# A change to a kernel

A Trainium2 kernel in Tile. Each change is traced through the code before it is run; then its result is given, and at the end why.

## The reference

~~~python
import numpy as np
def setup_inputs():
    batch, n_heads, seq, head_dim = 8, 12, 1024, 64
    return {
        "attn_weights": np.random.randn(batch, n_heads, seq, seq).astype(np.float32),
        "v": np.random.randn(batch, n_heads, seq, head_dim).astype(np.float32),
    }
def reference(attn_weights: np.ndarray, v: np.ndarray) -> np.ndarray:
    return np.einsum('bhqs,bhsd->bhqd', attn_weights, v).astype(np.float32)
import numpy as _np_drawn
_drawn = setup_inputs
def setup_inputs():
    _np_drawn.random.seed(5946337)
    return _drawn()
~~~

## The kernel

This version passes the check below.

~~~python
from contextlib import ExitStack
import concourse.bass as bass
import concourse.tile as tile
from concourse import bass_utils, mybir
from concourse.bass import ds, ts
from concourse._compat import with_exitstack
@with_exitstack
def kernel_body(
    ctx: ExitStack,
    tc: tile.TileContext,
    attn_weights: bass.AP,
    v: bass.AP,
    out: bass.AP,
):
    nc = tc.nc
    fp32 = mybir.dt.float32
    bf16 = mybir.dt.bfloat16
    PE, DVE, ACT = (getattr(mybir.EngineType, x) for x in ("PE", "DVE", "Activation"))
    B, H, Q, S = attn_weights.shape
    D = v.shape[-1]
    NH = B * H
    P = 128
    VH = 4
    VP = P // VH
    G = Q // VP // 2
    GH = G // 2
    HP = P // 2
    KW = S // (2 * P)
    SB = S // P
    VB = S // VP // SB
    NV = NH // VH
    NU = 2 * NV
    BURST = 8
    HELD_FROM = NV - 8
    BY_SYNC = NV - 4
    RING = 5
    NO = 2 * RING
    HALVED = (0, NU - 2, NU - 1)
    def slot(q):
        return q % NO
    attn_q = attn_weights.rearrange("b (hq four) (p r) s -> (b hq) (four p) (r s)", four=VH, p=VP)
    out_q = out.rearrange("b (hq four) (p r) d -> (b hq) (four p) (r d)", four=VH, p=VP)
    out_2 = out.rearrange("b h q d -> (b h) q d").rearrange(
        "(hq two four) (p r) d -> hq (four p) two (r d)", two=2, four=VH, p=VP
    )
    v_2 = v.rearrange("b h q d -> (b h) q d").rearrange(
        "(hq two four) (p r) d -> hq (four p) two (r d)", two=2, four=VH, p=VP
    )
    def on_dve(g):
        return g % 8 in (0, 2, 4, 5, 7)
    def count_of(g):
        return sum(on_dve(x) == on_dve(g) for x in range(g + 1))
    PER_DVE = sum(on_dve(g) for g in range(G))
    PER_ACT = G - PER_DVE
    with tc.tile_critical(no_gpsimd_drain=True):
        sem = tc.alloc_semaphore
        sb = lambda name, shape, dt: nc.alloc_sbuf_tensor(name, shape, dt).ap()
        ident = sb("ident", [P, P], fp32)
        spread = sb("spread", [P, VB, P], bf16)
        abf = [sb(f"abf{i}", [P, G, S], bf16) for i in range(2)]
        at = sb("at", [P, G, KW, P, 2], bf16)
        vr = sb("vr", [P, 2, VB, SB * D], bf16)
        vbf = sb("vbf", [P, SB, VH, D], bf16)
        ot = sb("ot", [P, GH, P], fp32)
        osb = sb("osb", [P, NO, 2 * G, D], fp32)
        v32 = osb[:, ds(NO - 2, 2)].rearrange("p n r d -> p (n r d)")
        bank = [nc.alloc_psum_tensor(f"bank{i}", [P, 512], fp32).ap() for i in range(8)]
        pt = [b.rearrange("p (k j) -> p k j", k=KW) for b in bank[:4]]
        po = bank[4:6]
        px = bank[6:8]
        s_abf = [sem(f"s_abf{i}") for i in range(2)]
        s_second = {n: sem(f"s_second{n}") for n in HALVED}
        s_v0, s_v = sem("s_v0"), sem("s_v")
        s_osb, s_held, s_end = sem("s_osb"), sem("s_held"), sem("s_end")
        s_t = {True: sem("s_t_dve"), False: sem("s_t_act")}
        s_sp = [sem("s_sp_dve"), sem("s_sp_act")]
        s_m = [sem("s_m_dve"), sem("s_m_act")]
        s_back = sem("s_back")
        s_cp = [sem(f"s_cp{g}") for g in range(G - 4)]
        s_last = [sem("s_last_dve"), sem("s_last_act")]
        s_ot = [sem(f"s_ot{h}") for h in range(2)]
        s_vbf = [sem(f"s_vbf{h}") for h in range(2)]
        s_out, s_fin = sem("s_out"), [sem("s_fin0"), sem("s_fin1")]
        s_memset, s_const, s_vr = sem("s_memset"), sem("s_const"), sem("s_vr")
        s_half, s_free = sem("s_half"), sem("s_free")
        pe = nc.tensor
        def transpose_g(a, g, n):
            if g >= 4:
                pe.wait_ge(s_cp[g - 4], n)
            words = a[:, g].bitcast(fp32).rearrange("p (c k) -> p k c", k=KW)
            for k in range(KW):
                last = pe.matmul(
                    out=pt[g % 4][:, k],
                    lhsT=words[:, k],
                    rhs=ident,
                    is_transpose=True,
                    start=(k == 0),
                    stop=(k == KW - 1),
                )
            last.then_inc(s_t[on_dve(g)])
        def spread_v(two, banks):
            for h, ps in enumerate(banks):
                rows = ds(h * VP, VP)
                for b in range(VB):
                    last = pe.matmul(
                        out=ps,
                        lhsT=spread[rows, b],
                        rhs=vr[rows, two, b],
                        start=(b == 0),
                        stop=(b == VB - 1),
                    )
                last.then_inc(s_sp[h % 2])
        def transpose_back(parts=((0, 4, px[0]), (4, 4, px[1]))):
            for j0, jn, ps in parts:
                for j in range(jn):
                    last = pe.matmul(
                        out=ps[:, ds(j * P, P)],
                        lhsT=ot[:, j0 + j],
                        rhs=ident,
                        is_transpose=True,
                        start=(j == 0),
                        stop=(j == jn - 1),
                    )
                last.then_inc(s_back)
        def multiply(outs, h, half):
            n = 0
            for kw in range(KW):
                for par in range(2):
                    last = pe.matmul(
                        out=outs,
                        lhsT=vbf[:, 2 * kw + par, h],
                        rhs=at[:, ds(half * GH, GH), kw, ds(h * VP, VP), par],
                        start=(n == 0),
                        stop=(n == SB - 1),
                    )
                    n += 1
            return last
        def wait_both(s, n):
            for x in s:
                pe.wait_ge(x, n)
        def pe_unit(i, n, loaded, it):
            pe.wait_ge(*loaded)
            for g in range(G):
                if g == GH:
                    pe.wait_ge(s_half, n)
                transpose_g(abf[i], g, n)
            wait_both(s_ot, n)
            if i == 0:
                pe.wait_ge(s_vr, it)
                odd = pe.snap((it - 1) % 2)
                with pe.If(odd > 0):
                    spread_v(1, po + px)
                with pe.Else():
                    spread_v(0, po + px)
                wait_both(s_vbf, it * 2)
            transpose_back()
            wait_both(s_last, n)
            for hp in range(2):
                for h in range(2):
                    for half in range(2):
                        outs = po[hp][ds(half * D, D), ds(h * GH * VP, GH * VP)]
                        last = multiply(outs, 2 * hp + h, half)
                last.then_inc(s_m[hp])
        pe.wait_ge(s_const, 1 + VH)
        with nc.Fori(1, NV + 1, 1, engines=(PE,)) as it:
            loaded = pe.snap(it * 16)
            second = pe.snap(it * 2)
            first = pe.snap(second - 1)
            pe_unit(0, first, (s_abf[0], loaded), it)
            pe_unit(1, second, (s_abf[1], loaded), it)
        wait_both(s_ot, NU + 1)
        transpose_back()
        def engine(dve):
            eng = nc.vector if dve else nc.scalar
            copy = nc.vector.tensor_copy if dve else nc.scalar.copy
            per = PER_DVE if dve else PER_ACT
            e = 0 if dve else 1
            def spread_copy(h, ps, count):
                eng.wait_ge(s_sp[e], count)
                copy(
                    out=vbf[:, :, h], in_=ps.rearrange("p (k d) -> p k d", k=SB)
                ).then_inc(s_vbf[e])
            def back_copy(rows, j0, jn, ps, count):
                eng.wait_ge(s_back, count)
                return copy(
                    out=rows.rearrange("p (half j) d -> p j half d", half=2)[:, ds(j0, jn)],
                    in_=ps[:, ds(0, jn * P)].rearrange("p (j half d) -> p j half d", half=2, d=D),
                )
            def back_copies(rows, count, free=None):
                if free is not None:
                    eng.wait_ge(s_free, free)
                for k in range(2):
                    last = back_copy(rows, 4 * k, 4, px[k], count + k + 1)
                last.then_inc(s_out)
            def copy_g(g, count):
                eng.wait_ge(s_t[dve], count)
                ins = copy(
                    out=at[:, g].rearrange("c k j two -> c (k j two)"),
                    in_=bank[g % 4].bitcast(bf16),
                )
                if g < G - 4:
                    ins.then_inc(s_cp[g])
                elif g == (G - 1 if dve else G - 2):
                    ins.then_inc(s_last[e])
            def product(count):
                eng.wait_ge(s_m[e], count)
                copy(
                    out=ot.rearrange("c j (h p) -> c h j p", h=VH)[:, ds(2 * e, 2)],
                    in_=po[e].rearrange("c (h j p) -> c h j p", h=2, j=GH),
                ).then_inc(s_ot[e])
            mine = [g for g in range(G) if on_dve(g) == dve]
            def unit(n, base, rows, free):
                of_t, of_sp, of_back, of_m = base
                for g in mine:
                    copy_g(g, of_t + (n * per + count_of(g)))
                if n % 2 == 0:
                    spread_copy(e, po[e], of_sp + (n + 1))
                    spread_copy(2 + e, px[e], of_sp + (n + 2))
                if not dve:
                    back_copies(rows, of_back + 2 * n, free)
                product(of_m + (n + 1))
            un = 2 if dve else 4
            with nc.Fori(1, 2 * NV // un + 1, 1, engines=(DVE if dve else ACT,)) as it:
                base = [eng.snap(it * (un * k) - un * k) for k in (per, 1, 2, 1)]
                if not dve:
                    free = eng.snap(it + 0)
                    this = eng.snap((it - 1) % RING * 2)
                    last = eng.snap((it + (RING - 2)) % RING * 2)
                for n in range(un):
                    rows = None
                    if not dve:
                        at_slot = last + 1 if n == 0 else this + (n - 1) // 2
                        rows = osb[:, ds(at_slot, 1), ds((n - 1) % 2 * G, G)].rearrange(
                            "p one r d -> p (one r) d"
                        )
                    unit(n, base, rows, free if n == 1 and not dve else None)
            k = 1 - e
            rows = osb[:, slot(NV - 1), ds(G, G)]
            back_copy(rows, 4 * k, 4, px[k], 2 * NU + k + 1).then_inc(s_fin[k])
        nc.vector.memset(ident, 0.0).then_inc(s_memset)
        nc.vector.memset(spread, 0.0).then_inc(s_memset)
        for h in range(2):
            nc.vector.memset(ot[:, :, ds(h * HP, HP)], 0.0).then_inc(s_ot[h])
        nc.vector.wait_ge(s_v0, 16 * 4)
        nc.vector.tensor_copy(out=vr.rearrange("p two b x -> p (two b x)"), in_=v32).then_inc(s_vr, 2)
        engine(True)
        engine(False)
        pool = nc.gpsimd
        def load_attn(n):
            pieces = [(0, GH), (GH, GH)] if n in HALVED else [(0, G)]
            for g0, gn in pieces:
                pool.dma_start(
                    out=abf[n % 2][:, ds(g0, gn)].rearrange("p g s -> p (g s)"),
                    in_=attn_q[n // 2][:, ds((n % 2 * G + g0) * S, gn * S)],
                ).then_inc(s_abf[n % 2] if g0 == 0 else s_second[n], 16)
        def load_v(iv):
            pool.dma_start(
                out=vr.rearrange("p two b x -> p two (b x)"), in_=v_2[iv]
            ).then_inc(s_v, 16)
        def store(q, fours, eng, done):
            eng.wait_ge(s_out, 2 * (q + fours) + 1)
            at_slot = osb[:, ds(slot(q), fours)].rearrange("p n r d -> p n (r d)")
            eng.dma_start(
                out=out_2[q // 2] if fours == 2 else out_q[q],
                in_=at_slot if fours == 2 else at_slot[:, 0],
                **({"single_packet": True} if eng is pool else {}),
            ).then_inc(done, 16)
        load_attn(0)
        load_attn(1)
        pool.wait_ge(s_memset, 2)
        pool.affine_select(
            out=ident,
            in_=ident,
            compare_op=mybir.AluOpType.not_equal,
            fill=1.0,
            base=0,
            pattern=[[-1, P]],
            channel_multiplier=1,
        ).then_inc(s_const)
        for h in range(VH):
            pool.wait_ge(s_const, h + 1)
            pool.affine_select(
                out=spread[ds(h * VP, VP)],
                in_=spread[ds(h * VP, VP)],
                compare_op=mybir.AluOpType.not_equal,
                fill=1.0,
                base=0,
                pattern=[[1, VB], [-1, P]],
                channel_multiplier=VB,
            ).then_inc(s_const)
        for n in range(NU - 2):
            q, i = n // 2, n % 2
            if i == 0 and q % 2 == 1 and q + 1 < NV:
                for s in s_sp:
                    pool.wait_ge(s, 2 * q + 2)
                load_v((q + 1) // 2)
            pool.wait_ge(s_t[True], (n + 1) * PER_DVE)
            load_attn(n + 2)
            if i == 0 and q % BURST == 0 and 0 < q <= HELD_FROM:
                for k in range(q - BURST, q, 2):
                    store(k, 2, pool, s_osb)
            if i == 1 and q % BURST == 1 and 1 < q:
                pool.wait_ge(s_osb, 16 * (q // 2))
                pool.sem_inc(s_free, BURST // 2)
        for q in range(HELD_FROM, BY_SYNC, 2):
            store(q, 2, pool, s_held)
        pool.drain()
        v32_2 = v32.rearrange("p (two x) -> p two x", two=2)
        for two, p0, pn in ((0, 0, P), (1, 0, 96), (1, 96, 22), (1, 118, 10)):
            nc.sync.dma_start(
                out=v32_2[ds(p0, pn), two], in_=v_2[0][ds(p0, pn), two]
            ).then_inc(s_v0, 16)
        nc.sync.sem_inc(s_free, RING)
        def relay(to, of, n, by=1):
            nc.sync.wait_ge(of, n)
            nc.sync.sem_inc(to, by)
        relay(s_half, s_second[0], 16)
        relay(s_half, s_abf[1], 16)
        with nc.Fori(1, NV // 2, 1, engines=(mybir.EngineType.SP,)) as it:
            four, eight = (nc.sync.snap(it * x) for x in (32, 16))
            for n in range(4):
                relay(s_half, s_abf[n % 2], four + 16 * (n // 2))
                if n == 2:
                    relay(s_vr, s_v, eight, 2)
        for n in HALVED[1:]:
            relay(s_half, s_second[n], 16)
        store(NV - 4, 2, nc.sync, s_end)
        store(NV - 2, 1, nc.sync, s_end)
        rows = osb[:, slot(NV - 1)].rearrange("p (u half j) d -> p u half j d", u=2, half=2)
        outs = out_q[NV - 1].rearrange("p (u half j d) -> p u half j d", u=2, half=2, j=GH)
        nc.sync.wait_ge(s_out, NU)
        nc.sync.dma_start(out=outs[:, 0], in_=rows[:, 0]).then_inc(s_end, 16)
        for k in range(2):
            nc.sync.wait_ge(s_fin[k], 1)
            js = ds(4 * k, 4)
            nc.sync.dma_start(out=outs[:, 1, :, js], in_=rows[:, 1, :, js]).then_inc(s_end, 16)
        nc.sync.wait_ge(s_osb, 16 * (HELD_FROM // 2))
        nc.sync.wait_ge(s_held, 16 * (BY_SYNC - HELD_FROM) // 2)
        nc.sync.wait_ge(s_end, 16 * 5)
_INS = ['attn_weights', 'v']
_OUTS = [((8, 12, 1024, 64), 'float32')]
def kernel(**inputs):
    import numpy as _np
    import concourse.bacc as _bacc
    import concourse.tile as _tile
    from concourse import mybir as _mybir
    from concourse.bass_utils import run_bass_kernel_spmd as _run
    nc = _bacc.Bacc("TRN2", target_bir_lowering=False, num_devices=1)
    arrays, args = {}, []
    for name in _INS:
        a = _np.ascontiguousarray(inputs[name])
        if a.dtype.kind in "iu":
            a = a.astype(_np.int64)
        arrays[f"in_{name}_dram"] = a
        args.append(nc.dram_tensor(f"in_{name}_dram", a.shape, _mybir.dt.from_np(a.dtype), kind="ExternalInput").ap())
    for i, (shape, dtype) in enumerate(_OUTS):
        dt = _mybir.dt.from_np(_np.dtype(dtype))
        args.append(nc.dram_tensor(f"out_{i}_dram", shape, dt, kind="ExternalOutput").ap())
    with _tile.TileContext(nc) as tc:
        kernel_body(tc, *args)
    r = _run(nc, [arrays], core_ids=[0])
    got = tuple(r.results[0][f"out_{i}_dram"] for i in range(len(_OUTS)))
    return got[0]
~~~

## The check

Each version is built for the chip and then run in the instruction-level simulator with its race detector on. The run must end, and the outputs must be finite and agree with the reference within bounds. A version can fail by a data race, a semaphore race, a deadlock, NaN or inf, wrong values, a read of memory that it has not written, or a refusal by the build. The simulator fills memory that was never written with NaN and refuses most reads of bytes that still belong to an earlier tile. Tile gives a tile its slot at its first write; tiles of one tag take their slots in the order in which the code first writes them, while other ready work may be reordered; a deadlock over slots is found when the kernel is built.

## Change 1, to the kernel above

~~~diff
--- before.py
+++ after.py
@@ -241,7 +241,7 @@
         nc.vector.memset(spread, 0.0).then_inc(s_memset)
         for h in range(2):
             nc.vector.memset(ot[:, :, ds(h * HP, HP)], 0.0).then_inc(s_ot[h])
-        nc.vector.wait_ge(s_v0, 16 * 4)
+        nc.vector.wait_ge(s_v0, 16 * 5)
         nc.vector.tensor_copy(out=vr.rearrange("p two b x -> p (two b x)"), in_=v32).then_inc(s_vr, 2)
         engine(True)
         engine(False)
@@ -265,6 +265,7 @@
                 in_=at_slot if fours == 2 else at_slot[:, 0],
                 **({"single_packet": True} if eng is pool else {}),
             ).then_inc(done, 16)
+        pool.wait_ge(s_v0, 16)
         load_attn(0)
         load_attn(1)
         pool.wait_ge(s_memset, 2)
@@ -306,7 +307,7 @@
             store(q, 2, pool, s_held)
         pool.drain()
         v32_2 = v32.rearrange("p (two x) -> p two x", two=2)
-        for two, p0, pn in ((0, 0, P), (1, 0, 96), (1, 96, 22), (1, 118, 10)):
+        for two, p0, pn in ((0, 0, HP), (0, HP, HP), (1, 0, 96), (1, 96, 22), (1, 118, 10)):
             nc.sync.dma_start(
                 out=v32_2[ds(p0, pn), two], in_=v_2[0][ds(p0, pn), two]
             ).then_inc(s_v0, 16)
~~~

### Trace

1. The diff, hunk by hunk.
 - The DVE wait on `s_v0` goes from 16*4 to 16*5, ahead of the copy of `v32` into `vr`.
 - A new `pool.wait_ge(s_v0, 16)` stands in front of `load_attn(0)`. It touches `s_v0` and delays the Pool stream.
 - The SP list `(0, 0, P)` becomes `(0, 0, HP), (0, HP, HP)`. This touches `v32_2` (the last two slots of `osb`), `v_2[0]` and the increments of `s_v0`.

2. Are the bytes still covered? HP = P // 2 = 64. The pieces for two=0 are rows 0..63 and 64..127. For two=1 they are 0..95, 96..117 and 118..127. All 256 row halves are written exactly once. Both sides use `ds(p0, pn), two`, so the shapes match: [64, VB*SB*D] = [64, 4*8*64] = [64, 2048] fp32 each. `v32` is [128, 2*16*64*2] = [128, 4096], and half of it is 2048. Partition starts of 0, 64, 96 and 118 are DMA starts, with no engine operand involved. Nothing here is out of bounds.

3. Does the DVE copy wait for everything? There are five DMAs with `.then_inc(s_v0, 16)`, and no other line increments `s_v0`. The total is 80, and DVE waits for 16*5 = 80. That value is reachable only when all five have landed. `vr` is therefore built from complete data, and `s_vr` rises by 2 afterwards.

4. Can the new Pool wait hang? The SP stream starts with the five `nc.sync.dma_start` lines. No wait precedes them, because `relay(s_half, s_second[0], 16)` comes after them. So `s_v0` reaches 80 without Pool, and Pool passes its wait. SP then waits for `s_second[0]`, which comes from `load_attn(0)`, and that load is issued once Pool is free. PE waits for `s_const` at 5 and for `s_abf[0]`, which are also later Pool work. No cycle forms.

5. Which increments can meet `pool.wait_ge(s_v0, 16)`? SP issues five DMAs back to back with no wait between them. All five carry +16 on one semaphore, and the wait asks for 16 out of 80. For the value to mean one thing, the first DMA's full 16 would have to arrive before any part of the others. The Trainium skill's DMA page says that completion is not FIFO per issuing engine. It also says that each participating engine posts its own +1, and that HWDGE writes the remaining 16 − k at once.

6. By numbers: the 64-row pieces use k = 16. The (1, 96, 22) piece uses k = 11 if 22 is the slowest dimension, so 5 arrive at once. The (1, 118, 10) piece uses k = 10, so 6 arrive at once. That is 11 counts before any data has landed, and five early completions from any engines bring the value to 16. The rows 0..63 of `two=0` may still be in flight. Different increments can thus meet this wait, on an ordinary schedule. The same page warns against DMAs in flight sharing one semaphore where a wait looks for a partial sum.

7. Does anything behind the wait rely on the data? `load_attn(0)` writes `abf[0]` and `load_attn(1)` writes `abf[1]`; neither reads `v32` or `vr`. The first Pool write into `vr` is `load_v(1)` at n = 2, q = 1, behind `s_sp` >= 4. Each of those counts requires PE to have passed `s_vr`, which requires DVE at 80. So no bytes are damaged: the wait acts as pacing only, and values would stay right. The fault is in the semaphore protocol alone.

8. Do the other shared DMA semaphores take partial waits? `s_osb` is waited for at 16*(q//2): for q = 9 that is 64, exactly the four stores k = 0, 2, 4, 6 issued at q = 8. `s_held` is waited for at 32, both of its stores. `s_end` is waited for at 80, all five. `s_abf[i]` gets its next load only after `s_t[True]` shows that PE has passed the previous load. Each of these waits equals the whole amount in flight at that point. The new wait at 16 out of 80 is the only one that does not, so nothing excuses it.

9. Weighing: coverage, the DVE total and progress all hold, and no data race follows, since the Pool loads touch other buffers. What remains is a wait at 16 that any mix of five unordered DMA completions can satisfy. It sits at the very start and exists on every run, so a detector that follows semaphores should meet it first. The forecast is a semaphore race. The residual doubt is whether the detector tolerates a partial wait that guards no data.

Verdict before the run: it fails with a semaphore race (chance of passing: 12 in 100).

### Result

The version failed with a semaphore race.

~~~text
SemaphoreRace: Pool (I-702) waits for semaphore $105 s_v0 >= 16, which can be met by SP (I-877) (incremented it to 16) and also by SP (I-881) (incremented it to 80): on hardware the wait may pass after either.
~~~

## Trying a fix

Steps 5 and 6 found this fault. In the message, Pool's I-702 is the new `pool.wait_ge(s_v0, 16)`; SP's I-877, reaching 16, and I-881, reaching 80, are the first and last of five DMAs. The first piece needs its own semaphore, which DVE must also await.

~~~diff
--- before.py
+++ after.py
@@ -72,4 +72,5 @@
         s_second = {n: sem(f"s_second{n}") for n in HALVED}
         s_v0, s_v = sem("s_v0"), sem("s_v")
+        s_v_first = sem("s_v_first")
         s_osb, s_held, s_end = sem("s_osb"), sem("s_held"), sem("s_end")
         s_t = {True: sem("s_t_dve"), False: sem("s_t_act")}
@@ -242,5 +243,6 @@
         for h in range(2):
             nc.vector.memset(ot[:, :, ds(h * HP, HP)], 0.0).then_inc(s_ot[h])
-        nc.vector.wait_ge(s_v0, 16 * 5)
+        nc.vector.wait_ge(s_v_first, 16)
+        nc.vector.wait_ge(s_v0, 16 * 4)
         nc.vector.tensor_copy(out=vr.rearrange("p two b x -> p (two b x)"), in_=v32).then_inc(s_vr, 2)
         engine(True)
@@ -266,5 +268,5 @@
                 **({"single_packet": True} if eng is pool else {}),
             ).then_inc(done, 16)
-        pool.wait_ge(s_v0, 16)
+        pool.wait_ge(s_v_first, 16)
         load_attn(0)
         load_attn(1)
@@ -311,5 +313,5 @@
             nc.sync.dma_start(
                 out=v32_2[ds(p0, pn), two], in_=v_2[0][ds(p0, pn), two]
-            ).then_inc(s_v0, 16)
+            ).then_inc(s_v_first if two == 0 and p0 == 0 else s_v0, 16)
         nc.sync.sem_inc(s_free, RING)
         def relay(to, of, n, by=1):
~~~

Only the rows 0..63 DMA of `two=0` raises `s_v_first`, so Pool's 16 is its full count. The other four bring `s_v0` to 64, and DVE waits for both totals before reading `v32`. SP still issues all five without a wait, so no cycle forms. One more semaphore is allocated, a small risk against the 256 on the core, of which some are reserved. A hidden second fault is the main doubt, and step 7 found no data dependence behind the Pool wait. Chance of passing: 94 in 100.

The patched version passed the check.

The run confirms that the separate semaphore clears the race and that the build takes one more semaphore; the patched version was not run on a chip. The patch cures the fault: Pool still waits for the rows 0..63 piece alone, and DVE still waits for all five pieces. It adds no order beyond what the change asked for and gives up no part of it. The run tested the four edits together, none of them alone.

## Why change 1 failed

A wait may count only part of a semaphore's total if each increment that it leaves out is ordered after the wait or after the increments that it counts. The other loads were ordered after neither: the Trainium skill's page on DMA says that completion is not FIFO per issuing engine. Before the change the one wait on this semaphore was DVE's, for the full total of four loads.

On a chip (not run) the early pass would damage nothing: `load_attn(0)` and `load_attn(1)` write only `abf`, and DVE still waited for all 80. Only the pacing would vary.

The trace in hindsight. The forecast was right. Step 5 decided it, and step 6 gave the arithmetic, which recounts to 5 + 6 + 5 = 16; both hold. Step 9 left open whether the detector tolerates a partial wait that guards no data; the message settles that it does not. The finding of step 7, that no bytes are at risk, comes from the code and is not tested by either run. The patched version passed with the order of the loads unchanged, which fits a fault in the semaphore protocol alone. No step rested on left-out lines.

To carry over. When a change adds a wait for part of a semaphore's total, check whether several DMAs in flight increment that semaphore. If they do, and the increments left out are ordered neither after the wait nor after the ones it counts, the partial value identifies none of them, even where the wait only paces other work.
